# A change to a kernel

A Trainium2 kernel in raw Bass. Each change is traced through the code before it is run; then its result is given, and at the end why.

## The inputs

From the reference program:

~~~python
D_MODEL = 1024
BATCH = 1
SEQ = 128
DEPTH = 1
DEC_BATCH = 1
DEC_SEQ = 512
PAST_LEN = 128
GRID_W = 64
D_MIX = D_MODEL
GLA_HEADS = 4
GLA_WIDTH = D_MIX // 2
GLA_DV = GLA_WIDTH // GLA_HEADS
GLA_DK = GLA_DV // 2
GLA_LOWRANK = 16
GLA_GATE_NORM = 16.0
GLA_CHUNK = 64
SGU_WIDTH = D_MIX - GLA_WIDTH
SGU_GROUPS = 4
SGU_CH = SGU_WIDTH // SGU_GROUPS
SGU_CHUNK = 128
N_EXPERTS = 16
EC_CAPACITY_FACTOR = 2
D_EXPERT = 2048
EPS = 1e-6
QK_W = GLA_HEADS * GLA_DK
OFF_Q = 0
OFF_K = OFF_Q + QK_W
OFF_V = OFF_K + QK_W
OFF_G = OFF_V + GLA_WIDTH
OFF_AF = OFF_G + GLA_WIDTH
OFF_AB = OFF_AF + GLA_LOWRANK
OFF_U = OFF_AB + GLA_LOWRANK
OFF_SV = OFF_U + SGU_WIDTH
D_IN = OFF_SV + SGU_WIDTH
kernel_name = "hybrid_gla_sgu_ecmoe_diffusion_step"
_drawn_inputs = setup_inputs
def setup_inputs(seed: int = 0) -> dict:
    key = jax.random.key(seed)
    ks = jax.random.split(key, 32)
    f32 = jnp.float32
    nrm = lambda i, shape, s: jax.random.normal(ks[i], shape, f32) * s
    st_shape = (DEC_BATCH, DEPTH, GLA_HEADS, GLA_DK, GLA_DV)
    return {
        "x_prompt": nrm(0, (BATCH, SEQ, D_MODEL), 1.0),
        "x_sample": nrm(1, (DEC_BATCH, DEC_SEQ, D_MODEL), 1.0),
        "state_gla_fwd": nrm(2, st_shape, 0.5),
        "state_gla_bwd": nrm(3, st_shape, 0.5),
        "c": nrm(4, (DEC_BATCH, D_MODEL), 1.0),
        "c_ctx": nrm(5, (D_MODEL,), 1.0),
        "ada_w": nrm(6, (DEPTH, D_MODEL, 6 * D_MODEL), 0.5 * D_MODEL ** -0.5),
        "ada_b": nrm(7, (DEPTH, 6 * D_MODEL), 0.02),
        "norm1_w": 1.0 + nrm(8, (DEPTH, D_MODEL), 0.02),
        "w_in": nrm(9, (DEPTH, D_MODEL, D_IN), D_MODEL ** -0.5),
        "gla_wa2_f": nrm(10, (DEPTH, GLA_LOWRANK, QK_W), GLA_LOWRANK ** -0.5),
        "gla_ba_f": nrm(11, (DEPTH, QK_W), 0.1),
        "gla_wa2_b": nrm(12, (DEPTH, GLA_LOWRANK, QK_W), GLA_LOWRANK ** -0.5),
        "gla_ba_b": nrm(13, (DEPTH, QK_W), 0.1),
        "gla_norm_w": 1.0 + nrm(14, (DEPTH, GLA_DV), 0.02),
        "sgu_norm_w": 1.0 + nrm(15, (DEPTH, SGU_WIDTH), 0.02),
        "sgu_ws": nrm(16, (DEPTH, SGU_GROUPS, SGU_CHUNK, SGU_CHUNK), SGU_CHUNK ** -0.5),
        "sgu_bs": 1.0 + nrm(17, (DEPTH, SGU_GROUPS, SGU_CHUNK), 0.02),
        "w_out": nrm(18, (DEPTH, D_MIX, D_MODEL), D_MIX ** -0.5),
        "norm2_w": 1.0 + nrm(19, (DEPTH, D_MODEL), 0.02),
        "router_w": nrm(20, (DEPTH, D_MODEL, N_EXPERTS), D_MODEL ** -0.5),
        "exp_w1": nrm(21, (DEPTH, N_EXPERTS, D_MODEL, D_EXPERT), D_MODEL ** -0.5),
        "exp_w3": nrm(22, (DEPTH, N_EXPERTS, D_MODEL, D_EXPERT), D_MODEL ** -0.5),
        "exp_w2": nrm(23, (DEPTH, N_EXPERTS, D_EXPERT, D_MODEL), D_EXPERT ** -0.5),
        "final_norm_w": 1.0 + nrm(24, (D_MODEL,), 0.02),
    }
def setup_inputs(seed=0):
    import zlib
    import numpy as np
    out = dict(_drawn_inputs(seed))
    spreads = {}
    factors = {'state_gla_fwd': 8.0,
     'state_gla_bwd': 8.0,
     'gla_norm_w': 8.0,
     'sgu_norm_w': 8.0,
     'sgu_bs': 8.0,
     'norm2_w': 8.0,
     'final_norm_w': 2.873}
    for name, (base, spread) in spreads.items():
        noise = np.random.default_rng([zlib.crc32(name.encode()), seed]).standard_normal(out[name].shape)
        drawn = base * np.exp(spread * noise) if base else spread * noise
        out[name] = __import__('jax').numpy.asarray(drawn.astype(out[name].dtype))
    for name, factor in factors.items():
        out[name] = (out[name] * factor).astype(out[name].dtype)
    return out
~~~

## The kernel

This version passes the check below. Parts that the changes do not touch are left out, as marked.

~~~python
from contextlib import ExitStack
import numpy as np
import concourse.bass as bass
from concourse import mybir
ALU = mybir.AluOpType
ACT = mybir.ActivationFunctionType
F32 = mybir.dt.float32
I32 = mybir.dt.int32
U32 = mybir.dt.uint32
AX_X = mybir.AxisListType.X
P = 128
D = 1024
KT = D // P
SAMPLE, PROMPT = 512, 128
TILES = (SAMPLE + PROMPT) // P
ST = SAMPLE // P
TOK = SAMPLE + PROMPT
HEADS, DK, DV = 4, 64, 128
CH = 64
# ... lines 20 to 22 left out
GATE_NORM = 16.0
GROUPS = 4
EXPERTS = 16
FE = 2048
CAP_S, CAP_P = 2 * SAMPLE // EXPERTS, 2 * PROMPT // EXPERTS
SLOTS = CAP_S + CAP_P
GRID_W = 64
EPS = 1e-6
LAST = EXPERTS - 1
COL_QK, COL_V, COL_G, COL_A, COL_U, COL_SV = 0, 512, 1024, 1536, 1568, 2080
BANKS = 8
ADA_ORDER = [0, 2, 1, 3] + list(range(4, 12))
# ... lines 35 to 38 left out
SHIFT1, SCALE1, GATE1, SHIFT2, SCALE2, GATE2 = 0, 8, 16, 24, 32, 40
# ... lines 40 to 55 left out
PLACED = {("out", ST, 0): 0, ("out", ST, 1): 1, ("pS",): 2, ("adaR", 11): 3, ("g2", 0): 4, ("g2", 2): 5, ("slotsS",): 7,
          ("adaT", 11): 6, ("g2", 1): 2, ("g2", 3): 3, ("XS", 0): 4, ("XS", 1): 7, ("hT", ST, 0): 5,
          ("hT", ST, 1): 6, ("logit", ST): 4, ("pP",): 7, ("slots",): 5, ("XP",): 6}
def job_numbers():
    names = [("posC",)] + [("posR", t) for t in range(ST)] + [("vec",)]
    names += [("adaR", 0)] + [("xT", k) for k in LATE_KT] + [("xTp", h) for h in range(2)]
    names += [("adaR", 2), ("adaT", 0)] + [("xT", k) for k in FIRST_KT] + [("adaT", 2)]
    names += [("qkS", m) for m in range(4)] + [("adaR", 1), ("adaT", 1), ("adaR", 3), ("adaT", 3)]
    names += [("qkP",), ("adaR", 4), ("wsT",)]
    names += [("aS",), ("aP",)] + [("zS", h) for h in range(HEADS)] + [("zP",)]
    names += [("v", t) for t in range(TILES)] + [("adaT", 4), ("adaR", 5)]
    names += [("g", t) for t in range(TILES)] + [("adaT", 5), ("adaR", 6)]
# ... lines 68 to 70 left out
    names += [("adaT", 6), ("adaR", 7)]
    names += [("sv", 0), ("sv", 1), ("mix", 0), ("o", 0)] + [(name, t - i) for t in range(2, TILES) for i, name in enumerate(("sv", "mix"))]
    names += [("adaT", 7), ("adaR", 8), ("adaR", 9), ("mix", ST)] + [("adaT", 8), ("adaT", 9), ("bias_two",), ("mT", 0, 0), ("mT", 0, 1), ("bias",)]
    for t in range(2, TILES + 1):
        if t < TILES:
            names += [("attF", t), ("attB", t)]
        names += [("o", t - 1), ("out", t - 2, 0)]
        names += [("adaR", 10)] * (t == 3) + [("adaT", 10)] * (t == 4)
        names += [("mT", t - 1, 0), ("mT", t - 1, 1)]
        if t >= 3:
            names += [("hT", t - 3, 0), ("hT", t - 3, 1)]
# ... lines 82 to 88 stand in the diff
    for name in names:
        bank = PLACED.get(name)
        if bank is None:
            bank, turn = turn % BANKS, turn + 1
        numbers[name] = in_bank[bank] * BANKS + bank
        in_bank[bank] += 1
    return numbers, in_bank
JOB, TRUNK_IN_BANK = job_numbers()
# ... lines 97 to 102 left out
PART = 32
PADDED = 3 * PART
PARTS = 3
EXPERT_CHUNKS = [(which, k2) for k2 in range(KT // 2) for which in range(2)]
# ... lines 107 to 116 left out
    before = [i for i in range(n) if CHUNK_SLOT[i] == slot]
# ... lines 118 to 121 left out
def trunk_kernel(nc, x_prompt, x_sample, s0_f, s0_b, c, c_ctx, ada_w, ada_b, norm1_w, w_in, wa2_f, ba_f,
                 wa2_b, ba_b, gla_norm_w, sgu_norm_w, sgu_ws, sgu_bs, w_out, norm2_w, router_w, w1, w3, w2,
                 final_norm_w, table, pos_row, pos_col, y_prompt, y_sample, new_f, new_b):
    with ExitStack() as ctx:
        def sb(name, cols):
            return ctx.enter_context(nc.sbuf_tensor(name, [P, cols], F32))
        def sem(name):
            return ctx.enter_context(nc.semaphore(name))
# ... lines 130 to 138 left out
        bias_two = sb("bias_two", EXPERTS)[0:2]
        x1_scale = sb("x1_scale", TILES)
        silu_c = sb("silu_c", PART * KT)[:].rearrange("p (k w) -> p k w", w=PART)
        mod = sb("mod", 96)[:].rearrange("p (k w) -> p k w", w=2)
        amp1 = sb("amp1", 2 * KT)[:].rearrange("p (k w) -> p k w", w=2)
        amp2 = sb("amp2", 2 * KT)[:].rearrange("p (k w) -> p k w", w=2)
        router = sb("router", KT * EXPERTS)[:].rearrange("p (k e) -> p k e", e=EXPERTS)
        bias_rows = sb("bias_rows", 2 * EXPERTS)[:].rearrange("p (w e) -> p w e", w=2)
        router_amp = sb("router_amp", 2 * KT * EXPERTS)[:].rearrange("p (w k e) -> p w k e", w=2, e=EXPERTS)
        x = sb("x", TILES * D)[:].rearrange("p (t d) -> p t d", t=TILES)
        feat = sb("feat", TILES * D)
        hT = feat[:].rearrange("p (k n) -> p k n", k=KT)
        xn2 = feat[:].rearrange("p (t d) -> p t d", t=TILES)
        probs = sb("probs", TILES * EXPERTS)[:].rearrange("p (t e) -> p t e", t=TILES)
        stats = sb("stats", 160)
        logits = sb("logits", TILES * EXPERTS)[:].rearrange("p (t e) -> p t e", t=TILES)
# ... lines 155 to 190 left out
        top_work = both[0:EXPERTS, 10240:10880]
        top_at = both[0:EXPERTS, 10880:10976].bitcast(U32)
        top_val = both[0:EXPERTS, 10976:11072]
        top_rows = both[0:EXPERTS, 11072:12096].rearrange("p (i n) -> p i n", i=8)
        quarter_at = both[0:EXPERTS, 12096:12224].rearrange("p (a n) -> p a n", a=4)
        xe = both[:, 0:768].rearrange("p (k n) -> p k n", k=KT)
        xq = both[:, 768:1536].rearrange("p (r n) -> p r n", r=PARTS)
        xe_rows_p = both[0:CAP_P, 2560:3584]
        xe_rows = both[0:SLOTS, 1536:2560]
# ... lines 200 to 210 left out
        last_rows = both[0:SLOTS, 9216:10240]
        last_out = both[0:SLOTS, 10240:11264]
        last_out_p = both[0:CAP_P, 11264:12288]
        last_sq = both[0:SLOTS, 12288:12800]
# ... lines 215 to 239 left out
        last_loaded = sem("last_loaded")
        last_half = sem("last_half")
        last_squared = sem("last_squared")
        last_recip = sem("last_recip")
# ... lines 244 to 249 stand in the diff
        acc_loaded = [sem(f"acc_loaded{t}") for t in range(TILES)]
        gathered = sem("gathered")
        gathered_p = sem("gathered_p")
        xq_turned = sem("xq_turned")
# ... lines 254 to 256 left out
        slots_ready = sem("slots_ready")
# ... lines 258 to 311 left out
        router_amp_ready = sem("router_amp_ready")
# ... lines 313 to 322 left out
        def bank(n):
            return psum[:, n % BANKS, :]
        def wait_filled(eng, n):
            eng.wait_ge(psum_filled[n % BANKS], n // BANKS + 1)
        def wait_stored(eng, n):
            eng.wait_ge(psum_stored[n % BANKS], n // BANKS + 1)
# ... lines 329 to 333 left out
        def stored(ins, n):
            ins.then_inc(psum_stored[n % BANKS], 1)
# ... lines 336 to 360 left out
        def wait_trunk_chunk_read(sp, n):
            name, col = TRUNK_CHUNKS[n][0]
            if name == "ada":
                wait_filled(sp, JOB["adaR", col // 512])
# ... lines 365 to 392 left out
        def _(sp):
# ... lines 394 to 426 left out
            def load_expert_chunk(m, expert):
                slot = EXPERT_SLOT[m % RING]
                if m < 8:
                    which, k2 = EXPERT_CHUNKS[m]
                    src = (w1, w3)[which][0, bass.ds(expert, 1)].rearrange("a (p k) n -> p (a k) n", p=P)[:, 2 * k2:2 * k2 + 2, :]
# ... lines 432 to 465 left out
        def _(pool):
# ... lines 467 to 477 left out
            for i, src in enumerate((norm2_w[0], ada_b[0, 128 * SHIFT2:128 * SHIFT2 + D], ada_b[0, 128 * SCALE2:128 * SCALE2 + D])):
                pool.dma_start(vecs2[:, i, :], src.rearrange("(p k) -> p k", k=KT)).then_inc(vecs2_loaded, 16)
            pool.dma_start(sgu_w, sgu_norm_w.to_broadcast([P, 512])).then_inc(sguw_loaded, 16)
            wait_filled(pool, JOB["adaR", 3])
            nc.gpsimd.memset(att, 0.0).then_inc(pool_zeroed, 1)
            pool.wait_ge(ident_loaded, 16)
            nc.gpsimd.tensor_scalar(twice_diag, ident, 1.0, None, ALU.add).then_inc(twice_diag_ready, 1)
# ... lines 485 to 499 left out
                        .then_inc(gathered, 16)
            for t in range(3):
                double_diagonal(t)
            for t in range(ST):
# ... lines 504 to 513 stand in the diff
            pool.dma_start(final_w, final_norm_w.rearrange("(a n) -> a n", a=1).to_broadcast([P, D])).then_inc(final_loaded, 16)
            pool.wait_ge(xn2_saved, 16 * TILES)
            pool.wait_ge(slots_ready, 2)
            pool.indirect_dma_start(out=xe_rows_p, out_offset=None, in_=xn2_dram,
                                    in_offset=bass.IndirectOffsetOnAxis(ap=slot_first_p[0:CAP_P, 0:1], axis=0)).then_inc(gathered_p, 16)
            gather(1)
            for expert in range(LAST):
                if expert + 2 < EXPERTS:
                    pool.wait_ge(xq_turned, expert + 1)
                    gather(expert + 2)
                wait_role_stored(pool, "Y_A", expert)
                pool.wait_ge(acc_saved, 16 * (TILES + expert))
                pool.indirect_dma_start(out=acc_dram, out_offset=bass.IndirectOffsetOnAxis(ap=slot_tok[0:SLOTS, expert:expert + 1], axis=0),
                                        in_=y[0:SLOTS, :], in_offset=None, compute_op=ALU.add).then_inc(acc_saved, 16)
            pool.wait_ge(acc_saved, 16 * (TILES + LAST))
# ... lines 529 to 534 stand in the diff
                                    out_offset=bass.IndirectOffsetOnAxis(ap=slot_tok[0:CAP_S, LAST:EXPERTS], axis=0),
                                    in_=last_out[0:CAP_S, :], in_offset=None).then_inc(last_saved, 16)
            pool.wait_ge(last_moved, 1)
            pool.indirect_dma_start(out=y_prompt.rearrange("b n d -> (b n) d"),
                                    out_offset=bass.IndirectOffsetOnAxis(ap=slot_out_p[0:CAP_P, LAST:EXPERTS], axis=0),
                                    in_=last_out_p, in_offset=None).then_inc(last_saved, 16)
        @block.tensor
        def _(pe):
            def ada_product(c5):
                w = wait_trunk_chunk(pe, CHUNK_OF["ada", 512 * c5])
                n = JOB["adaR", c5]
                wait_bank_free(pe, n)
                for i in range(2):
                    for gr in range(4):
                        kt = 4 * i + gr
                        mm = nc.tensor.matmul(bank(n)[gr * PART:(gr + 1) * PART, :], silu_c[:, kt, :], w[:, kt, :],
                                              start=(i == 0), stop=(i == 1))
                filled(mm, n)
            def ada_turn(c5):
                wait_stored(pe, JOB["adaR", c5])
# ... lines 555 to 559 left out
            def ada_turn_by_row(c5):
                wait_stored(pe, JOB["adaR", c5])
# ... lines 562 to 564 left out
                rows = ada_rows[:, ADA_ORDER.index(c5) % 2, :].rearrange("p (m k) -> p k m", k=KT)
                at = (c5 % 2) * (P // 2)
                for k8 in range(KT):
                    mm = nc.tensor.matmul(bank(n)[at:at + P // 2, 2 * k8:2 * k8 + 2], rows[:, k8, :], sel, start=True, stop=True)
                filled(mm, n)
            def project(name, col, tiles=range(TILES)):
                w = wait_trunk_chunk(pe, CHUNK_OF["in", col])
                for t in tiles:
                    n = JOB[name, t]
                    wait_bank_free(pe, n)
                    for kt in range(KT):
                        mm = nc.tensor.matmul(bank(n), hT[:, kt, t * P:(t + 1) * P], w[:, kt, :],
# ... lines 577 to 594 left out
            ada_product(0)
# ... lines 596 to 611 left out
            ada_product(2)
# ... lines 613 to 697 left out
            for t in range(TILES):
# ... lines 699 to 703 left out
                for hd in range(HEADS):
                    for half, n in enumerate(jobs):
                        rows = slice(half * CH, (half + 1) * CH)
# ... lines 707 to 770 left out
            ada_product(8)
            ada_product(9)
# ... lines 773 to 775 left out
            def mix_turn(t):
                pe.wait_ge(o_ready, t + 1)
                pe.wait_ge(s_ready, t + 1)
                for half in range(2):
                    n = JOB["mT", t, half]
# ... lines 781 to 785 left out
            def mix_out(t, half):
                wait_stored(pe, JOB["mT", t, 0])
                wait_stored(pe, JOB["mT", t, 1])
# ... lines 789 to 794 left out
            def by_row(rows):
                return rows.rearrange("p (m k) -> p k m", k=KT)
            def route_turn(t):
                pe.wait_ge(x1_ready, t + 1)
                for half in range(2):
                    n = JOB["hT", t, half]
# ... lines 801 to 805 left out
            def route(t):
                w = 0 if t < ST else 1
                n = JOB["logit", t]
                wait_bank_free(pe, n)
                wait_stored(pe, JOB["hT", t, 0])
                wait_stored(pe, JOB["hT", t, 1])
                for kt in range(KT):
                    mm = nc.tensor.matmul(bank(n)[:, 0:EXPERTS], h2T[:, kt, :], router_amp[:, w, kt, :],
                                          start=(kt == 0), stop=(kt == KT - 1))
                filled(mm, n)
            def route_bias_sums():
                n = JOB["bias_two",]
                wait_bank_free(pe, n)
                for kt in range(KT):
                    mm = nc.tensor.matmul(bank(n)[0:2, 0:EXPERTS], mod[:, SHIFT2 + kt, 0:2], router[:, kt, :], start=(kt == 0), stop=(kt == KT - 1))
                filled(mm, n)
            def route_bias():
                wait_stored(pe, JOB["bias_two",])
                n = JOB["bias",]
                wait_bank_free(pe, n)
                for w in range(2):
                    mm = nc.tensor.matmul(bank(n)[:, w * EXPERTS:(w + 1) * EXPERTS], ident[0:2, w:w + 1].to_broadcast([2, P]), bias_two,
# ... lines 828 to 834 left out
            for t in range(2, TILES + 1):
# ... lines 836 to 839 left out
                if t == 3:
                    ada_product(10)
# ... lines 842 to 845 left out
                    route_turn(t - 3)
                mix_out(t - 2, 1)
                if t == 3:
                    pe.wait_ge(router_amp_ready, 1)
# ... lines 850 to 856 stand in the diff
            wait_bank_free(pe, n)
            for t in range(ST):
                mm = nc.tensor.transpose(bank(n)[0:EXPERTS, t * P:(t + 1) * P], probs[:, t, 0:EXPERTS], ident)
            filled(mm, n)
            mix_out(ST, 0)
            mix_out(ST, 1)
            pe.wait_ge(mod_summed, 11)
            gate_rows("g2", GATE2, (0, 2))
            pe.wait_ge(top_rows_ready, 1)
            n = JOB["slotsS",]
            wait_bank_free(pe, n)
            filled(nc.tensor.transpose(bank(n)[:, 0:EXPERTS], top_rows[:, 0, :], ident[0:EXPERTS, 0:EXPERTS]), n)
# ... lines 869 to 872 left out
            for half in range(2):
                n = JOB["XS", half]
                wait_bank_free(pe, n)
                for j in range(4):
                    kt = 4 * half + j
                    mm = nc.tensor.transpose(bank(n)[:, j * CAP_S:(j + 1) * CAP_S], by_row(xe_rows[0:CAP_S, :])[:, kt, :],
                                             ident[0:CAP_S, 0:CAP_S])
# ... lines 880 to 887 stand in the diff
                wait_bank_free(pe, n)
                filled(nc.tensor.transpose(bank(n)[0:EXPERTS, 0:P], probs[:, ST, 0:EXPERTS], ident), n)
            def all_slots():
                pe.wait_ge(top_rows_ready, 2)
                n = JOB["slots",]
                wait_bank_free(pe, n)
                for i in range(8):
                    mm = nc.tensor.transpose(bank(n)[:, i * EXPERTS:(i + 1) * EXPERTS], top_rows[:, i, :], ident[0:EXPERTS, 0:EXPERTS])
# ... lines 896 to 905 left out
            def expert_products(expert, first=False, last=False):
                def up(which, part, kt, w):
# ... lines 908 to 910 left out
                    for f4 in range(4):
                        mm = nc.tensor.matmul(role_bank(role)[f4 * PART:(f4 + 1) * PART, :], xe[:, kt, part * PART:(part + 1) * PART],
# ... lines 913 to 916 left out
                def up_chunk(which, k2):
                    return wait_expert_chunk(pe, EXPERT_CHUNKS.index((which, k2)), expert).rearrange("p (k n) -> p k n", k=2)
# ... lines 919 to 936 left out
                def down_chunk(i):
                    return wait_expert_chunk(pe, 8 + i, expert).rearrange("p (k n) -> p k n", k=4)
                if not first:
                    pe.wait_ge(xe_ready, expert)
# ... lines 941 to 946 stand in the diff
                                for r in (0, 1):
                                    up(which, r, kt, w)
                            if (k2, which) in behind:
                                behind[k2, which]()
                for k2 in range(KT // 2 - 1):
                    for which in range(2):
                        w = up_chunk(which, k2)
                        for kt in (2 * k2, 2 * k2 + 1):
# ... lines 955 to 983 left out
        def _(act):
            steps = [0]
            def link(ins):
                steps[0] += 1
                ins.then_inc(act_step, 1)
                act.wait_ge(act_step, steps[0])
            act.dma_start(ident, table[:, 0:P]).then_inc(ident_loaded, 16)
            for row, src in vec_sources:
                act.dma_start(vec_rows[row:row + src.shape[0], 0:src.shape[1]], src).then_inc(vecs_loaded, 16)
# ... lines 993 to 995 left out
            def store_ada_rows(first, end):
                for at in range(first, end):
                    n = JOB["adaR", ADA_ORDER[at]]
                    wait_filled(act, n)
                    if at == 10:
                        act.wait_ge(o_ready, 1)
                    elif at == 11:
                        wait_filled(act, JOB["adaT", 10])
                    elif at >= 2:
                        wait_filled(act, JOB["adaT", ADA_ORDER[at - 2]])
                    stored(nc.scalar.copy(ada_rows_of(ADA_ORDER[at]), bank(n)), n)
# ... lines 1007 to 1017 left out
            nc.scalar.activation(xn[:, ST - 1, :], x[:, ST - 1, :], ACT.Copy, scale=stats[:, 10 + ST - 1:10 + ST]).then_inc(xn_ready, 1)
            store_ada_rows(0, 1)
            for kt in LATE_KT[0::2]:
                n = JOB["xT", kt]
                wait_filled(act, n)
                stored(nc.scalar.copy(hT[:, kt, 0:SAMPLE], bank(n)), n)
            n = JOB["xTp", 0]
            wait_filled(act, n)
            stored(nc.scalar.copy(hT[:, 0:4, SAMPLE:TOK], bank(n).rearrange("p (k n) -> p k n", k=4)), n)
            store_ada_rows(1, 2)
            act.dma_start(ws, sgu_ws[0].rearrange("g p q -> p g q")).then_inc(ws_loaded, 16)
            for first, four in ((0, FIRST_KT), (4, LATE_KT)):
# ... lines 1030 to 1043 left out
                for kt in four[0::2]:
                    ins = nc.scalar.activation(hT[:, kt, SAMPLE:TOK], hT[:, kt, SAMPLE:TOK], ACT.Identity, bias=mod[:, SHIFT1 + kt, 1:2],
                                               scale=amp1[:, kt, 1:2])
# ... lines 1047 to 1049 left out
            for m in range(5):
                n = JOB["qkS", m] if m < 4 else JOB["qkP",]
                wait_filled(act, n)
                for mm in ([m] if m < 4 else range(4)):
                    dst, scale = (q, DK ** -0.5) if mm < 2 else (k, 1.0)
# ... lines 1055 to 1068 left out
            nc.scalar.activation(rem, rem, ACT.Ln, bias=1.0).then_inc(z_ln, 1)
# ... lines 1070 to 1077 left out
            nc.scalar.activation(z, cum, ACT.Exp, scale=1.0 / GATE_NORM).then_inc(exp_cum, 1)
            act.wait_ge(rem_ready, 1)
            nc.scalar.activation(rem, rem, ACT.Exp, scale=1.0 / GATE_NORM).then_inc(exp_rem, 1)
            act.wait_ge(exp_cum, 1)
            nc.scalar.activation(cum, cum, ACT.Exp, scale=-1.0 / GATE_NORM).then_inc(exp_neg, 1)
            nc.scalar.activation(chunk_decay, stats[:, 40:80].rearrange("p (h n) -> p h n", h=HEADS), ACT.Exp,
                                 scale=1.0 / GATE_NORM).then_inc(decay_ready, 1)
# ... lines 1085 to 1088 left out
            store_ada_rows(6, 7)
# ... lines 1090 to 1095 left out
            for ck in range(CHUNKS):
# ... lines 1097 to 1099 left out
                if ck < SCH:
                    moves = [(slice(0, DK), ck + 1)] * (ck + 1 < SCH) + [(slice(DK, P), ck - 1)] * (ck > 0)
                    dsts = [(rows, states[rows, to, :, :]) for rows, to in moves]
                elif ck == SCH:
                    dsts = [(slice(0, DK), states[0:DK, SCH + 1, :, :]), (slice(DK, P), fin[DK:P, :, :])]
                else:
                    dsts = [(slice(0, DK), fin[0:DK, :, :]), (slice(DK, P), states[DK:P, SCH, :, :])]
                for rows, dst in dsts:
                    ins = nc.scalar.copy(dst, src[rows])
# ... lines 1109 to 1113 left out
            def mix_store(t):
                n = JOB["mT", t, 0]
# ... lines 1116 to 1120 left out
                stored(nc.scalar.activation(mixT[:, t % 2, 0:4, :], bank(n).rearrange("p (k n) -> p k n", k=4), ACT.Identity,
                                            bias=0.0, scale=vecs[:, V_GLAW:V_GLAW + 1]), n)
                n = JOB["mT", t, 1]
# ... lines 1124 to 1128 left out
            def scale_rows(t):
# ... lines 1130 to 1132 left out
                nc.scalar.activation(xn2[:, t, :], x[:, t, :], ACT.Copy, scale=x1_scale[:, t:t + 1]).then_inc(xn2_ready, 1)
            def o_store(t):
                n = JOB["o", t]
                wait_filled(act, n)
                if t >= 3:
                    wait_filled(act, JOB["mT", t - 2, 0])
# ... lines 1139 to 1141 left out
            def h2_store(t):
                n = JOB["hT", t, 0]
                wait_filled(act, n)
                if t > 0:
                    wait_filled(act, JOB["logit", t - 1])
# ... lines 1147 to 1151 left out
            store_ada_rows(7, 8)
# ... lines 1153 to 1160 left out
            store_ada_rows(8, 10)
            mix_store(0)
            for t in range(2, TILES + 1):
                o_store(t - 1)
                if t == 3:
                    store_ada_rows(10, 11)
                mix_store(t - 1)
                if t >= 3:
                    h2_store(t - 3)
                square(t - 2)
                if t < TILES:
                    scale_rows(t - 2)
# ... lines 1173 to 1181 stand in the diff
                half = qd % 2
                strips = [slice(CAP_S * half, CAP_S * (half + 1))] if qd < 2 else [slice(PART * at, PART * (at + 1)) for at in (half, half + 2)]
# ... lines 1184 to 1189 stand in the diff
            act.wait_ge(max_ready, 2)
            nc.scalar.activation(logits[:, ST:TILES], logits[:, ST:TILES], ACT.Exp).then_inc(exp_ready, 1)
            def expert_work(expert):
                def silu(r):
                    role = f"R1_{r}"
# ... lines 1195 to 1202 left out
                expert_work(expert)
            expert_work(LAST)
            for i, t in enumerate(OUT_ORDER):
                act.wait_ge(acc_loaded[t], 16)
# ... lines 1207 to 1212 stand in the diff
                                     accum_out=stats[0:SLOTS, 145 + half:146 + half]).then_inc(last_squared, 1)
                act.wait_ge(last_squared, half + 1)
            act.wait_ge(last_recip, 1)
            nc.scalar.activation(stats[0:SLOTS, 148:149], stats[0:SLOTS, 147:148], ACT.Sqrt).then_inc(last_rs, 1)
            act.wait_ge(last_scaled, 1)
            nc.scalar.copy(last_out_p, last_out[CAP_S:SLOTS, :]).then_inc(last_moved, 1)
        @block.vector
        def _(dve):
            steps = [0]
            def link(ins):
                steps[0] += 1
                ins.then_inc(vec_step, 1)
                dve.wait_ge(vec_step, steps[0])
            def mean_recip(out, sums, width, then, own=link):
                own(nc.vector.tensor_scalar(out, sums, 1.0 / width, EPS, ALU.mult, ALU.add))
                nc.vector.reciprocal(out, out).then_inc(then, 1)
            wait_filled(dve, JOB["posC",])
            for t in range(ST):
                dve.wait_ge(x_loaded[t], 16)
                nc.vector.tensor_tensor(x[:, t, 512:D], x[:, t, 512:D], bank(JOB["posC",]), ALU.add)
                n = JOB["posR", t]
                wait_filled(dve, n)
                ins = nc.vector.tensor_tensor(x[:, t, 0:512], x[:, t, 0:512], bank(n), ALU.add)
# ... lines 1236 to 1249 left out
            def store_mod_by_row(first, end):
                dve.wait_ge(vecs2_loaded, 48)
                for c5 in range(first, end):
                    n = JOB["adaT", c5]
                    wait_filled(dve, n)
                    half = slice((c5 % 2) * (P // 2), (c5 % 2 + 1) * (P // 2))
                    base, i = (SHIFT2, 1) if c5 < 8 else (SCALE2, 2)
                    stored(nc.vector.tensor_tensor(mod[half, base:base + KT, :], bank(n)[half, 0:2 * KT].rearrange("p (k c) -> p k c", k=KT),
                                                   vecs2[half, i, :, None].to_broadcast([P // 2, KT, 2]), ALU.add), n)
# ... lines 1259 to 1261 left out
            def store_mod(first, end, wait=True):
                for c5 in range(first, end):
                    n = JOB["adaT", c5]
                    wait_filled(dve, n)
                    dst = mod[:, 4 * c5:4 * c5 + 4, :]
                    quarters = bank(n).rearrange("p (j q c) -> p j c q", j=4, q=4)[:, :, 0:2, :]
                    stored(nc.vector.tensor_reduce(dst, quarters, AX_X, ALU.add), n)
                    wait_stored(dve, n)
                    nc.vector.tensor_tensor(dst, dst, vecs[:, V_ADAB + 4 * c5:V_ADAB + 4 * c5 + 4, None].to_broadcast([P, 4, 2]),
                                            ALU.add).then_inc(mod_summed, 1)
                if wait:
                    dve.wait_ge(mod_summed, end)
            for kt in LATE_KT[1::2]:
                n = JOB["xT", kt]
                wait_filled(dve, n)
                stored(nc.vector.tensor_copy(hT[:, kt, 0:SAMPLE], bank(n)), n)
            n = JOB["xTp", 1]
            wait_filled(dve, n)
            stored(nc.vector.tensor_copy(hT[:, 4:8, SAMPLE:TOK], bank(n).rearrange("p (k n) -> p k n", k=4)), n)
            for first, four in ((0, FIRST_KT), (4, LATE_KT)):
# ... lines 1282 to 1284 left out
                ks = slice(first, first + 4)
                nc.vector.scalar_tensor_tensor(amp1[:, ks, :], mod[:, SCALE1 + first:SCALE1 + first + 4, :], 1.0,
                                               vecs[:, V_N1 + first:V_N1 + first + 4, None].to_broadcast([P, 4, 2]), ALU.add, ALU.mult)\
                    .then_inc(mod_ready, 1)
                dve.wait_ge(mod_ready, first // 4 + 1)
                for kt in four[1::2]:
                    n = JOB["xT", kt]
                    src = bank(n) if first == 0 else hT[:, kt, 0:SAMPLE]
# ... lines 1293 to 1335 left out
            nc.vector.tensor_tensor(cum4[DK:P], cum4[DK:P], z4[DK:P], ALU.add).then_inc(cum_ready, 1)
# ... lines 1337 to 1339 left out
            k2 = k.rearrange("p h n -> p (h n)")
# ... lines 1341 to 1344 left out
            nc.vector.tensor_tensor(rem, k2, rem, ALU.mult).then_inc(kdT_ready, 1)
            dve.wait_ge(exp_neg, 1)
            dve.wait_ge(kdT_ready, 1)
            nc.vector.tensor_tensor(k2, k2, cum, ALU.mult).then_inc(ke_ready, 1)
            dve.wait_ge(ident_loaded, 16)
            nc.vector.tensor_reduce(sel, ident.rearrange("p (q c) -> p c q", q=4)[:, 0:2, :], AX_X, ALU.add).then_inc(sel_ready, 1)
# ... lines 1351 to 1380 left out
            def head_norm(t):
# ... lines 1382 to 1384 left out
                link(nc.vector.tensor_reduce(stats[:, 104:108], squares.rearrange("p (g n) -> p g n", g=HEADS), AX_X, ALU.add))
# ... lines 1386 to 1388 left out
                link(nc.vector.tensor_tensor(o3, o3, stats[:, 108:112, None].to_broadcast([P, HEADS, P]), ALU.mult))
# ... lines 1390 to 1394 left out
            def mix_store(t):
# ... lines 1396 to 1399 left out
                for gr in range(GROUPS):
                    cols = slice(gr * P, (gr + 1) * P)
                    ins = nc.vector.scalar_tensor_tensor(s[:, t, cols], sgu_sq[:, cols], vecs[:, V_BS + gr:V_BS + gr + 1],
                                                         s[:, t, cols], ALU.add, ALU.mult)
# ... lines 1404 to 1406 left out
            for t in range(TILES):
                wait_stored(dve, JOB["sv", t])
                sv = s_vn(t)
                link(nc.vector.tensor_tensor(sgu_sq, sv, sv, ALU.mult))
                link(nc.vector.tensor_reduce(stats[:, 80:84], sgu_sq.rearrange("p (g n) -> p g n", g=GROUPS), AX_X, ALU.add))
# ... lines 1412 to 1423 left out
            def second_amps():
                link(nc.vector.scalar_tensor_tensor(amp2, mod[:, SCALE2:SCALE2 + KT, :], 1.0,
                                                    vecs2[:, 0, :, None].to_broadcast([P, KT, 2]), ALU.add, ALU.mult))
                dve.wait_ge(router_loaded, 16)
                for w in range(2):
                    ins = nc.vector.tensor_tensor(router_amp[:, w], router, amp2[:, :, w:w + 1].to_broadcast([P, KT, EXPERTS]), ALU.mult)
                ins.then_inc(router_amp_ready, 1)
            def residual(t, half):
                w = 0 if t < ST else 1
                n = JOB["out", t, half]
                cols = slice(half * 512, (half + 1) * 512)
# ... lines 1435 to 1437 left out
                ins = nc.vector.tensor_tensor(x[:, t, cols], x[:, t, cols], out_tmp[:, half, :], ALU.add)
# ... lines 1439 to 1444 left out
            def store_route(t):
                n = JOB["hT", t, 1]
                wait_filled(dve, n)
                if t > 0:
                    wait_filled(dve, JOB["logit", t - 1])
                stored(nc.vector.tensor_copy(h2T[:, 4:8, :], bank(n).rearrange("p (k n) -> p k n", k=4)), n)
            def store_logits(t):
                n = JOB["logit", t]
                wait_filled(dve, n)
                dve.wait_ge(x1_rs, t + 1)
                stored(nc.vector.scalar_tensor_tensor(logits[:, t, :], bank(n)[:, 0:EXPERTS], x1_scale[:, t:t + 1],
                                                      bias_rows[:, 0 if t < ST else 1, :], ALU.mult, ALU.add), n)
# ... lines 1457 to 1459 left out
            stored(nc.vector.tensor_copy(bias_two, bank(n)[0:2, 0:EXPERTS]), n)
            for t in range(2, TILES + 1):
# ... lines 1462 to 1464 left out
                if t == 2:
                    for qd in range(4):
                        wait_stored(dve, JOB["g1", qd])
                    n = JOB["bias",]
# ... lines 1469 to 1474 stand in the diff
                if t == 4:
                    store_mod(10, 11)
                residual(t - 2, 1)
                if t < TILES:
# ... lines 1479 to 1481 left out
            def softmax(lo, hi):
# ... lines 1483 to 1485 left out
                link(nc.vector.tensor_reduce(top, part, AX_X, ALU.max))
                nc.vector.tensor_tensor(part, part, top[:, :, None].to_broadcast([P, n, EXPERTS]), ALU.subtract).then_inc(max_ready, 1)
                dve.wait_ge(exp_ready, 1 if lo == 0 else 2)
                total = stats[:, 120 + lo:120 + hi]
                link(nc.vector.tensor_reduce(total, part, AX_X, ALU.add))
# ... lines 1491 to 1506 stand in the diff
            x1_mean(ST - 1)
# ... lines 1508 to 1520 stand in the diff
            stored(nc.vector.tensor_copy(slot_first_s, bank(n)[:, 0:EXPERTS]), n)
            wait_stored(dve, n)
            nc.vector.tensor_copy(top_rows[:, 1, 0:CAP_S], top_val[:, 0:CAP_S]).then_inc(slots_ready, 1)
            nc.vector.tensor_copy(top_rows[:, 1, CAP_S:P], top_val[:, 0:CAP_S])
# ... lines 1525 to 1527 left out
            xe_parts = ((slice(0, CAP_S), 0), (slice(CAP_S, SLOTS), 1))
            def modulate(src, half, own, parts=xe_parts):
                kt = slice(4 * half, 4 * half + 4)
                first, end = parts[0][0].start, parts[-1][0].stop
                src = src[:, 0:4 * (end - first)].rearrange("p (k n) -> p k n", k=4)
                for slots, w in parts:
                    shape = [P, 4, slots.stop - slots.start]
                    ins = nc.vector.tensor_tensor(xe[:, kt, slots], src[:, :, slots.start - first:slots.stop - first],
                                                  amp2[:, kt, w:w + 1].to_broadcast(shape), ALU.mult)
                own(ins)
                for slots, w in parts:
                    shape = [P, 4, slots.stop - slots.start]
# ... lines 1540 to 1557 stand in the diff
                if i == 0:
                    link(ins)
            shape = [EXPERTS, 4, PART]
            for part in range(PARTS - 1):
                nc.vector.scalar_tensor_tensor(top_rows[:, 5 + part, :].rearrange("p (a n) -> p a n", a=4),
                                               top_rows[:, 0, None, part * PART:(part + 1) * PART].to_broadcast(shape), 4.0, quarter_at,
                                               ALU.mult, ALU.add)
            shape = [EXPERTS, 4, CAP_P]
            for twice in range(2):
                at = slice(twice * CAP_P, (twice + 1) * CAP_P)
                nc.vector.scalar_tensor_tensor(top_rows[:, 7, :].rearrange("p (a n) -> p a n", a=4)[:, :, at],
                                               top_rows[:, 0, None, CAP_S:SLOTS].to_broadcast(shape), 4.0, quarter_at[:, :, at],
                                               ALU.mult, ALU.add)
            nc.vector.tensor_copy(top_rows[:, 3, 0:CAP_P], top_at[:, CAP_S:SLOTS])
            for at in range(3):
                nc.vector.tensor_copy(top_rows[:, 2, at * PART:at * PART + CAP_P], top_val[:, CAP_S:SLOTS])
            nc.vector.tensor_copy(top_rows[:, 2, PADDED:PADDED + CAP_P], top_val[:, CAP_S:SLOTS]).then_inc(top_rows_ready, 1)
            n = JOB["slots",]
            wait_filled(dve, n)
            nc.vector.tensor_copy(slot_first_p, bank(n)[:, 4 * EXPERTS:5 * EXPERTS])
            nc.vector.tensor_copy(slot_quarter, bank(n)[:, 5 * EXPERTS:8 * EXPERTS].rearrange("p (r e) -> p r e", r=PARTS))
            nc.vector.tensor_copy(slot_tok, bank(n)[:, 0:EXPERTS]).then_inc(slots_ready, 1)
            nc.vector.tensor_copy(slot_out_p, bank(n)[:, 3 * EXPERTS:4 * EXPERTS])
            stored(nc.vector.tensor_copy(slot_prob, bank(n)[:, EXPERTS:3 * EXPERTS].rearrange("p (i e) -> p i e", i=2)), n)
# ... lines 1582 to 1585 left out
            slots = slice(CAP_S, SLOTS)
            link(nc.vector.tensor_tensor(xe[:, :, slots], src, amp2[:, :, 1:2].to_broadcast([P, KT, CAP_P]), ALU.mult))
            stored(nc.vector.tensor_tensor(xe[:, :, slots], xe[:, :, slots],
                                           mod[:, SHIFT2:SHIFT2 + KT, 1:2].to_broadcast([P, KT, CAP_P]), ALU.add), n)
            final_steps = [0]
            def link_final(ins):
                final_steps[0] += 1
                ins.then_inc(vec_final_step, 1)
                dve.wait_ge(vec_final_step, final_steps[0])
            def scale_tiles():
                dve.wait_ge(y_squared, TILES)
                mean_recip(stats[:, 135:135 + TILES], stats[:, 130:130 + TILES], D, y_recip, link_final)
# ... lines 1598 to 1602 left out
            def add_last():
                nc.vector.tensor_tensor(last_rows[0:CAP_S, 512:D], last_rows[0:CAP_S, 512:D], y[0:CAP_S, 512:D], ALU.add).then_inc(last_half, 1)
                dve.wait_ge(last_squared, 2)
                total = stats[0:SLOTS, 147:148]
                link_final(nc.vector.tensor_tensor(total, stats[0:SLOTS, 145:146], stats[0:SLOTS, 146:147], ALU.add))
                mean_recip(total, total, D, last_recip, link_final)
                dve.wait_ge(last_rs, 1)
                nc.vector.scalar_tensor_tensor(last_out, last_rows, stats[0:SLOTS, 148:149], final_w[0:SLOTS], ALU.mult, ALU.mult)\
                    .then_inc(last_scaled, 1)
            def expert_work(expert, last=False):
# ... lines 1613 to 1630 left out
                else:
                    dve.wait_ge(gathered, 16 + 48 + expert * 48)
                    for part in range(PARTS):
                        ins = nc.vector.transpose(xe[:, :, part * PART:(part + 1) * PART], xq[:, part, :].rearrange("p (i k) -> p k i", k=KT))
                    ins.then_inc(xq_turned, 1)
                    dve.wait_ge(xq_turned, expert + 1)
                    kinds = ((slice(0, CAP_S), 0), (slice(CAP_S, PADDED), 1))
                    for slots, w in kinds:
                        shape = [P, KT, slots.stop - slots.start]
                        ins = nc.vector.tensor_tensor(xe[:, :, slots], xe[:, :, slots], amp2[:, :, w:w + 1].to_broadcast(shape), ALU.mult)
                    link_expert(ins)
                    for slots, w in kinds:
                        shape = [P, KT, slots.stop - slots.start]
                        ins = nc.vector.tensor_tensor(xe[:, :, slots], xe[:, :, slots], mod[:, SHIFT2:SHIFT2 + KT, w:w + 1].to_broadcast(shape),
                                                      ALU.add)
# ... lines 1646 to 1649 left out
                for odd in range(2):
                    rows = slice(2 * PART * odd, 2 * PART * (odd + 1))
                    ins = nc.vector.scalar_tensor_tensor(y_pair[:, odd, :], y_b[rows], prob_now[rows, 1:2], gate2_p[rows], ALU.mult, ALU.mult)
                role_stored(ins, "Y_B")
                wait_role_stored(dve, "Y_B", expert)
                for half in range(2):
# ... lines 1656 to 1664 stand in the diff
                    ins = nc.vector.scalar_tensor_tensor(y[0:CAP_S, cols], y_a[rows], prob_now[rows, 0:1], gate2_s[rows], ALU.mult, ALU.mult)
                    if half == 0 and last:
                        link_final(ins)
                        nc.vector.tensor_tensor(last_rows[0:CAP_S, 0:512], last_rows[0:CAP_S, 0:512], y[0:CAP_S, 0:512], ALU.add)\
                            .then_inc(last_half, 1)
# ... lines 1670 to 1682 left out
def kernel(**inputs):
# ... lines 1684 to 1691 left out
    for name, a in named:
        arrays[f"in_{name}_dram"] = a
        args.append(nc.dram_tensor(f"in_{name}_dram", a.shape, _mybir.dt.from_np(a.dtype), kind="ExternalInput").ap())
    for i, shape in enumerate(_OUTS):
        args.append(nc.dram_tensor(f"out_{i}_dram", shape, F32, kind="ExternalOutput").ap())
# ... lines 1697 to 1699 left out
~~~

## The check

Each version is built for the chip and then run in the instruction-level simulator with its race detector on. The run must end, and the outputs must be finite and agree with the reference within bounds. A version can fail by a data race, a semaphore race, a deadlock, NaN or inf, wrong values, a read of memory that it has not written, or a refusal by the build. The simulator fills memory that was never written with NaN and refuses most reads of bytes that still belong to an earlier tile.

## Change 1, to the kernel above

~~~diff
--- before.py
+++ after.py
@@ -82,7 +82,7 @@
         names += [("out", t - 2, 1)]
         if t >= 3:
             names += [("logit", t - 3)]
-    names += [("hT", ST - 1, 0), ("hT", ST - 1, 1), ("adaR", 11), ("logit", ST - 1), ("pS",), ("out", ST, 0), ("out", ST, 1)]
+    names += [("hT", ST - 1, 0), ("hT", ST - 1, 1), ("logit", ST - 1), ("pS",), ("adaR", 11), ("out", ST, 0), ("out", ST, 1)]
     names += [("g2", 0), ("g2", 2), ("slotsS",), ("adaT", 11), ("g2", 1), ("g2", 3)]
     names += [("XS", 0), ("XS", 1), ("hT", ST, 0), ("hT", ST, 1), ("logit", ST), ("pP",), ("slots",), ("XP",)]
     numbers, in_bank, turn = {}, [0] * BANKS, 0
@@ -244,6 +244,8 @@
         last_rs = sem("last_rs")
         last_scaled = sem("last_scaled")
         last_moved = sem("last_moved")
+        prompt_joined = sem("prompt_joined")
+        prompt_added = sem("prompt_added")
         last_saved = sem("last_saved")
         xn2_saved = sem("xn2_saved")
         acc_saved = sem("acc_saved")
@@ -504,10 +506,10 @@
                 save_rows(t)
                 if t + 3 < TILES:
                     double_diagonal(t + 3)
-            wait_filled(pool, JOB["slotsS",])
+            wait_filled(pool, JOB["o", ST])
             nc.gpsimd.memset(xe[:, :, SLOTS:PADDED], 0.0).then_inc(xe_zeroed, 1)
             pool.wait_ge(xn2_saved, 16 * ST)
-            pool.wait_ge(slots_ready, 1)
+            wait_stored(pool, JOB["slotsS",])
             pool.indirect_dma_start(out=xe_rows[0:CAP_S, :], out_offset=None, in_=xn2_dram[0:SAMPLE, :],
                                     in_offset=bass.IndirectOffsetOnAxis(ap=slot_first_s[0:CAP_S, 0:1], axis=0)).then_inc(gathered, 16)
             save_rows(ST)
@@ -529,6 +531,11 @@
             pool.indirect_dma_start(out=last_rows, out_offset=None, in_=acc_dram,
                                     in_offset=bass.IndirectOffsetOnAxis(ap=slot_tok[0:SLOTS, LAST:EXPERTS], axis=0))\
                 .then_inc(last_loaded, 16)
+            pool.wait_ge(last_loaded, 16)
+            nc.gpsimd.drain()
+            pool.wait_ge(prompt_joined, 1)
+            rows = slice(CAP_S, SLOTS)
+            nc.gpsimd.tensor_tensor(last_rows[rows], last_rows[rows], y[rows], ALU.add).then_inc(prompt_added, 1)
             pool.wait_ge(y_saved, 16 * TILES)
             pool.wait_ge(last_scaled, 1)
             pool.indirect_dma_start(out=y_sample.rearrange("b n d -> (b n) d"),
@@ -850,7 +857,6 @@
                 if t >= 3:
                     route(t - 3)
             route_turn(ST - 1)
-            ada_product(11)
             route(ST - 1)
             pe.wait_ge(probs_ready, 1)
             n = JOB["pS",]
@@ -880,8 +886,7 @@
                 filled(mm, n)
             route_turn(ST)
             pe.wait_ge(xe_zeroed, 1)
-            for half in range(2):
-                wait_stored(pe, JOB["XS", half])
+            wait_stored(pe, JOB["XS", 0])
             def prompt_probs():
                 pe.wait_ge(probs_ready, 2)
                 n = JOB["pP",]
@@ -941,6 +946,8 @@
                 if first:
                     behind = {(0, 0): lambda: route(ST), (0, 1): prompt_probs, (1, 1): all_slots, (2, 1): prompt_rows}
                     for k2 in range(KT // 2 - 1):
+                        if k2 == 2:
+                            wait_stored(pe, JOB["XS", 1])
                         for which in range(2):
                             w = up_chunk(which, k2)
                             for kt in (2 * k2, 2 * k2 + 1):
@@ -1173,9 +1180,9 @@
             h2_store(ST - 1)
             scale_rows(ST - 1)
             nc.scalar.activation(stats[:, 157:158], x1_scale[:, 0:1], ACT.Exp)
-            store_ada_rows(11, 12)
             act.wait_ge(max_ready, 1)
             nc.scalar.activation(logits[:, 0:ST], logits[:, 0:ST], ACT.Exp).then_inc(exp_ready, 1)
+            store_ada_rows(11, 12)
             for qd, dst in ((0, gate2_s), (2, gate2_p), (1, gate2_s), (3, gate2_p)):
                 n = JOB["g2", qd]
                 wait_filled(act, n)
@@ -1184,6 +1191,14 @@
                 for rows in strips:
                     ins = nc.scalar.copy(dst[rows], bank(n)[rows])
                 stored(ins, n)
+            act.wait_ge(router_amp_ready, 1)
+            n = JOB["XS", 1]
+            wait_filled(act, n)
+            for j in range(4):
+                kt = 4 + j
+                ins = nc.scalar.activation(xe[:, kt, 0:CAP_S], bank(n)[:, j * CAP_S:(j + 1) * CAP_S], ACT.Identity,
+                                           bias=mod[:, SHIFT2 + kt, 0:1], scale=amp2[:, kt, 0:1])
+            stored(ins, n)
             square(ST)
             h2_store(ST)
             scale_rows(ST)
@@ -1207,6 +1222,7 @@
                 nc.scalar.activation(y_out[:, t, :], x[:, t, :], ACT.Square, accum_out=stats[:, 130 + i:131 + i]).then_inc(y_squared, 1)
             act.wait_ge(y_recip, 1)
             nc.scalar.activation(stats[:, 140:140 + TILES], stats[:, 135:135 + TILES], ACT.Sqrt).then_inc(y_rs, 1)
+            act.wait_ge(prompt_added, 1)
             for half in range(2):
                 act.wait_ge(last_half, half + 1)
                 nc.scalar.activation(last_sq, last_rows[:, half * 512:half * 512 + 512], ACT.Square,
@@ -1469,6 +1485,12 @@
                     wait_filled(dve, n)
                     stored(nc.vector.tensor_copy(bias_rows, bank(n)[:, 0:2 * EXPERTS].rearrange("p (w e) -> p w e", w=2)), n)
                     wait_stored(dve, n)
+                if t == TILES:
+                    wait_filled(dve, JOB["mT", ST - 1, 1])
+                    nc.vector.memset(top_rows, 0.0)
+                    for a in range(4):
+                        ins = nc.vector.memset(quarter_at[:, a, :], float(a))
+                    link(ins)
                 residual(t - 2, 0)
                 if t >= 3:
                     store_route(t - 3)
@@ -1491,16 +1513,19 @@
                 link(nc.vector.reciprocal(total, total))
                 nc.vector.tensor_tensor(probs[:, lo:hi, 0:EXPERTS], part, total[:, :, None].to_broadcast([P, n, EXPERTS]), ALU.mult)\
                     .then_inc(probs_ready, 1)
-            def top_start(name, work):
-                n = JOB[name,]
-                wait_filled(dve, n)
-                stored(nc.vector.tensor_copy(work, bank(n)[0:EXPERTS, 0:work.shape[1]]), n)
-                wait_stored(dve, n)
-            def top_round(work, r):
+            def top_round(work, r, name=None):
                 eight = slice(8 * r, 8 * r + 8)
-                link(nc.vector.max(top_val[:, eight], work))
-                nc.vector.max_index(top_at[:, eight], top_val[:, eight], work)
-                link(nc.vector.match_replace(out=work, in_to_replace=top_val[:, eight], in_values=work, imm_value=-1.0))
+                values = work if name is None else bank(JOB[name,])[0:EXPERTS, 0:work.shape[1]]
+                if name is not None:
+                    wait_filled(dve, JOB[name,])
+                link(nc.vector.max(top_val[:, eight], values))
+                nc.vector.max_index(top_at[:, eight], top_val[:, eight], values)
+                ins = nc.vector.match_replace(out=work, in_to_replace=top_val[:, eight], in_values=values, imm_value=-1.0)
+                if name is None:
+                    link(ins)
+                else:
+                    stored(ins, JOB[name,])
+                    wait_stored(dve, JOB[name,])
             work_s, work_p = top_work[:, 0:SAMPLE], top_work[:, SAMPLE:TOK]
             rounds_s, rounds_p = CAP_S // 8, CAP_P // 8
             store_route(ST - 1)
@@ -1508,13 +1533,8 @@
             store_logits(ST - 1)
             wait_stored(dve, JOB["logit", ST - 1])
             softmax(0, ST)
-            nc.vector.memset(top_rows, 0.0)
-            for a in range(4):
-                ins = nc.vector.memset(quarter_at[:, a, :], float(a))
-            link(ins)
-            top_start("pS", work_s)
             for r in range(rounds_s):
-                top_round(work_s, r)
+                top_round(work_s, r, "pS" if r == 0 else None)
             nc.vector.tensor_copy(top_rows[:, 0, 0:CAP_S], top_at[:, 0:CAP_S]).then_inc(top_rows_ready, 1)
             n = JOB["slotsS",]
             wait_filled(dve, n)
@@ -1540,18 +1560,16 @@
                     ins = nc.vector.tensor_tensor(xe[:, kt, slots], xe[:, kt, slots],
                                                   mod[:, SHIFT2 + 4 * half:SHIFT2 + 4 * half + 4, w:w + 1].to_broadcast(shape), ALU.add)
                 return ins
-            for half in range(2):
-                n = JOB["XS", half]
-                wait_filled(dve, n)
-                stored(modulate(bank(n), half, link, xe_parts[:1]), n)
+            n = JOB["XS", 0]
+            wait_filled(dve, n)
+            stored(modulate(bank(n), 0, link, xe_parts[:1]), n)
             store_route(ST)
             x1_mean(ST)
             store_logits(ST)
             wait_stored(dve, JOB["logit", ST])
             softmax(ST, TILES)
-            top_start("pP", work_p)
             for r in range(rounds_s, rounds_s + rounds_p):
-                top_round(work_p, r)
+                top_round(work_p, r, "pP" if r == rounds_s else None)
             for i in (0, 4):
                 to = CAP_S if i == 0 else 0
                 ins = nc.vector.tensor_scalar(top_rows[:, i, to:to + CAP_P], top_at[:, CAP_S:SLOTS], float(SAMPLE), None, ALU.add)
@@ -1656,9 +1674,8 @@
                     rows, cols = slice(PART * half, PART * (half + 1)), slice(512 * half, 512 * (half + 1))
                     ins = nc.vector.tensor_tensor(y[CAP_S:PADDED, cols], y_pair[rows, 0, :], y_pair[rows, 1, :], ALU.add)
                 if last:
-                    link_final(ins)
+                    ins.then_inc(prompt_joined, 1)
                     dve.wait_ge(last_loaded, 16)
-                    nc.vector.tensor_tensor(last_rows[CAP_S:SLOTS], last_rows[CAP_S:SLOTS], y[CAP_S:SLOTS], ALU.add)
                 wait_role_filled(dve, "Y_A", expert)
                 for half in range(2):
                     rows, cols = slice(CAP_S * half, CAP_S * (half + 1)), slice(512 * half, 512 * (half + 1))
~~~

### Trace

1. The hunks, in order.
- `job_numbers`: `("adaR", 11)` moves behind `("logit", ST - 1)` and `("pS",)` in the name list.
- Two new semaphores, `prompt_joined` and `prompt_added`.
- Pool: the `xe[:, :, SLOTS:PADDED]` memset waits on `JOB["o", ST]` filled; the first gather waits on `JOB["slotsS",]` stored instead of `slots_ready`.
- Pool: a new add of `y[64:80]` into `last_rows[64:80]`, with a drain and waits on `last_loaded` and `prompt_joined`.
- PE: `ada_product(11)` is deleted between `route_turn(ST - 1)` and `route(ST - 1)`.
- PE: waits only for `XS 0` before the experts; the wait for `XS 1` moves to `k2 == 2`.
- ACT: `store_ada_rows(11, 12)` moves behind the sample Exp.
- ACT: takes over the modulation of `XS 1`, writing `xe[:, 4:8, 0:64]` from bank 7.
- ACT: waits on `prompt_added` before the last squares.
- DVE: the `top_rows` and `quarter_at` memsets move into the loop at `t == TILES`.
- DVE: `top_start` goes; the first `top_round` reads PSUM directly. The old memsets go.
- DVE: modulates only `XS 0`; `pP` goes through `top_round`.
- DVE: the prompt add is replaced by an increment of `prompt_joined`.

2. Job numbers. `PLACED` gives `("adaR", 11): 3` and `("pS",): 2`, so neither advances `turn`. `("logit", ST - 1)` is `("logit", 3)`, not placed, and takes `turn % 8`. The three names keep their banks. Only if `logit 3` falls in bank 3 do the two swap their order there. The turn count cannot be formed, since part of the name list is left out. Call the number of `adaR 11` n = 8j + 3; its readers wait for `psum_filled[3] >= j + 1`.

3. Who fills `adaR 11` now? The product is `ada_product(c5)`, which takes `n = JOB["adaR", c5]`, writes `bank(n)` and ends in `filled(mm, n)`. The diff deletes `ada_product(11)` and adds no call anywhere. The printed loop holds only `if t == 3: ada_product(10)`. In the new name order the job belongs after `pS` and before `out ST 0`. The printed PE lines there run `filled(mm, n)` for `pS`, then `mix_out(ST, 0)`, with nothing between them. The old version passed with one call, so no second call with 11 can stand in the omitted lines: it would have filled the bank twice under one job number. The job is therefore never filled, and `psum_filled[3]` stays at j.

4. Who waits for it? ACT runs `store_ada_rows(11, 12)`. `ADA_ORDER = [0, 2, 1, 3] + list(range(4, 12))`, so `ADA_ORDER[11] = 11` and the first line is `wait_filled(act, n)`, that is `psum_filled[3] >= j + 1`. ACT reaches it right after the Exp on `logits[:, 0:ST]`, which increments `exp_ready`, so DVE's softmax and PE's `pS` transposes still complete.

5. Can another job in bank 3 meet that wait? The only later trunk job placed there is `("g2", 3): 3`, with index j + 1; the names after `adaR 11` are all in `PLACED`, and no other has bank 3. PE would have to get as far as `g2 3`. On the way stands `gate_rows("g2", GATE2, (0, 2))`, filling banks 4 and 5, then `pe.wait_ge(top_rows_ready, 1)` and the `slotsS` transpose, which DVE can serve. Next in name order is `("adaT", 11)`. Its call is in lines left out (869 to 872); both printed turn helpers, `ada_turn` and `ada_turn_by_row`, open with `wait_stored(pe, JOB["adaR", c5])`. With c5 = 11 this is `psum_stored[3] >= j + 1`.

6. That increment comes from `stored(nc.scalar.copy(ada_rows_of(ADA_ORDER[at]), bank(n)), n)`, the last line of the same `store_ada_rows` trip in which ACT is held at step 4. So ACT waits for a fill that no instruction makes, and PE waits for ACT's store. Independently of the turn, `g2 3` calls for its bank to be free; the body of `wait_bank_free` is left out, so this second block is noted and not relied on. Pool's gather still runs, but the `XS` transposes lie behind PE's block, so DVE stops at `wait_filled(dve, n)` for `XS 0` at the latest. The hang holds on every schedule. The weight chunk for column 512·11 also loses its reader: `wait_trunk_chunk_read` waits on `JOB["adaR", col // 512]`, so SP blocks too if it reuses that slot.

7. Does anything fail before the hang? The earlier memset of `xe[:, :, 80:96]` touches `both` columns inside 0:768 once `o ST` is filled, rather than at `slotsS`. The trunk's aliases in `both` are in lines left out, so the last reader of those bytes cannot be named; a race is possible there but not shown.

8. The moved memsets cover `both[0:16, 11072:12224]` and are guarded by `wait_filled(dve, JOB["mT", ST - 1, 1])`. Inside the loop `t` runs 2, 3, 4, 5 and the block fires once, at 5, so `link` counts one step as before. The first later write, `top_rows[:, 0, 0:CAP_S]`, follows that `link`. The trunk owners of these columns are also left out.

9. First `top_round` on PSUM: `max`, `max_index` and `match_replace` each read `bank(2)[0:16, 0:512]` as one PSUM input with `top_val` in SBUF, within the limit of one PSUM tensor input that the Trainium skill ("PSUM — Partial Sum Buffer") states for VectorE. The output `work` is SBUF. `stored` sits on `match_replace`, and `wait_stored` orders round 1's read of `work`. `psum_stored[2]` gets one increment, as with `top_start`.

10. Pool's gather now waits for `stored(nc.vector.tensor_copy(slot_first_s, ...), n)`, the very write of the indices it reads, so that read is ordered. `pool.wait_ge(slots_ready, 2)` is still met by two increments.

11. Places behind the hang, briefly. ACT's `XS 1` work reads `amp2` after `router_amp_ready` and increments `psum_stored[7]` once. In the first expert loop `k2` = 0, 1 use kt 0 to 3, and the wait at `k2 == 2` precedes kt 4, 5. Pool's add reads SBUF only, on partitions 64 to 79 for both inputs, after `last_loaded >= 16` and `prompt_joined >= 1`; ACT's squares wait on `prompt_added`. None of these is reached.

12. Weighing. The missing producer of `adaR 11` is certain and printed: a deleted call, a kept job name and a kept waiter. The possible races of steps 7 and 8 come earlier in time but rest on unseen aliases and carry new guards. No build rule is broken by the new operands as far as the printed lines go. The run is expected to stop with ACT at `wait_filled` on bank 3 and PE at `wait_stored` on the same bank: a deadlock.

Verdict before the run: it deadlocks (chance of passing: 3 in 100).

### Result

The version deadlocked.

~~~text
DeadlockException: Deadlock detected!
simulate(): machine quiescent with 7 timeline(s) still parked — deadlock:
  Core 0: PE waits for ACT, ACT waits for PE.
  The program has branches, so an instruction said to be still to come may never run.
  Core 0: PE is stuck at I-1692 (EventSemaphore, just before kernel.py:565): psum_stored3 (Sem111) is 18 and must be >= 19. ACT I-3057 (TensorCopy, kernel.py:1013) would add 1, but comes 1 instruction after I-3056, where ACT is stuck; 4 more instructions would add to it.
  Core 0: ACT is stuck at I-3056 (EventSemaphore, just before kernel.py:1013): psum_filled3 (Sem103) is 18 and must be >= 19. PE I-1707 (Matmult, kernel.py:723) would add 1, but comes 13 instructions after I-1692, where PE is stuck; 3 more instructions would add to it.
  Core 0: PL is stuck at I-306 (DMACopy, kernel.py:495): x1_ready (Sem210) is 4 and must be >= 5. DVE I-3730 (TensorTensor, kernel.py:1454) would add 1, but comes 6 instructions after I-3719, where DVE is stuck.
  Core 0: DVE is stuck at I-3719 (TensorReduce, kernel.py:1284): psum_filled6 (Sem106) is 17 and must be >= 18. PE I-1696 (Matmult, kernel.py:565) would add 1, but comes 4 instructions after I-1692, where PE is stuck; 5 more instructions would add to it.
  Core 0: SP is stuck at I-107 (DMACopy, kernel.py:438): psum_filled3 (Sem103) is 18 and must be >= 19. PE I-1707 (Matmult, kernel.py:723) would add 1, but comes 13 instructions after I-1692, where PE is stuck; 3 more instructions would add to it.
~~~

## Trying a fix

Steps 3 to 6 found it. PE's `psum_stored3` (18, needs 19) is the wait for `adaR 11`'s store; ACT's `psum_filled3` (18, needs 19) lacks the deleted `ada_product(11)`. The repair supplies that call between `pS` and `out ST 0`, as the name list has it.

~~~diff
--- before.py
+++ after.py
@@ -865,4 +865,5 @@
                 mm = nc.tensor.transpose(bank(n)[0:EXPERTS, t * P:(t + 1) * P], probs[:, t, 0:EXPERTS], ident)
             filled(mm, n)
+            ada_product(11)
             mix_out(ST, 0)
             mix_out(ST, 1)
~~~

The call fills bank 3 once, under the number that ACT and SP await; ACT's store then frees PE's turn, and DVE and Pool follow. The call adds no wait on later ACT work, since the sample Exp precedes `pS`. The remaining risk is what the deadlock hid, such as ACT's `XS 1` work, the prompt's top rounds and the final prompt add on Pool. Their guards look deliberate, so passing is likely. Chance of passing: 83 in 100.

The patched version passed the check.

The run confirms that the product was all the deadlock lacked, and that the other hunks pass the check beside it; no hunk was tested alone, and the patched version was not run on a chip. The patch cures the fault and keeps the moved `("adaR", 11)` and the rest of the change. The printed lines show no other place to mend. The forecast's aliases rest on left-out lines.

## Why change 1 failed

The rule comes from the code: `wait_filled` for job n needs `n // BANKS + 1` fills of its bank, so every job named and waited for must be filled once. Before the change the call between `route_turn(ST - 1)` and `route(ST - 1)` supplied that fill, at the job's place in the old name list.

On a chip (not run) the same waits cannot be met; the Trainium skill, "Debugging Trainium Hangs", lists unsatisfiable semaphore waits as a cause of hangs.

The trace in hindsight. Step 3 decided it, and steps 4 to 6 gave the cycle, with j = 18. Step 5 inferred the `adaT 11` call from left-out lines; PE's wait on `psum_stored3` fits it. Step 6's "Pool's gather still runs" is not contradicted: Pool's stop in a left-out helper is likely in `save_rows(ST)`, which follows the gather. DVE stopped before `XS 0`, within that step's bound, and SP did block. The doubts of steps 7 and 8 rested on left-out aliases; the patched version keeps the moved memsets and the simulator raised no race, which settles nothing about the chip.

To carry over. When a change reorders PSUM job names and deletes a producer call, check that a call still stands where it can run before the waits that need it: each job name that still has a `wait_filled` needs exactly one `filled` on its bank, and the fills of one bank must come in the order of their job numbers.
